# A change to a kernel

A Trainium2 kernel in Tile for eight cores. Each change is traced through the code before it is run; then its result is given, and at the end why.

## The inputs

From the reference program:

~~~python
D_MODEL = 2048
BATCH = 1
SEQ = 256
DEPTH = 2
D_CONV = D_MODEL // 2
CONV_WIDTH = 31
D_POOL = D_MODEL // 2
POOL_WINDOWS = (2, 4, 8, 16)
POOL_GROUP = D_POOL // len(POOL_WINDOWS)
D_SHORT = D_MODEL
SHORT_WIDTH = 3
D_FF = -(-8 * D_MODEL // (3 * 256)) * 256
N_EVEN = (DEPTH + 1) // 2
N_ODD = DEPTH // 2
EPS = 1e-6
kernel_name = 'hybrid_conformer_pool_shortconv_block'
_drawn_inputs = setup_float32
def setup_float32(seed: int = 0) -> dict:
    key = jax.random.key(0)
    ks = jax.random.split(key, 20)
    d = D_MODEL
    x = jax.random.normal(ks[0], (BATCH, SEQ, d), jnp.float32)
    mix_norm_e = 1.0 + 0.02 * jax.random.normal(ks[1], (N_EVEN, d), jnp.float32)
    w_in_e = _normal(ks[2], (N_EVEN, d, 2 * D_CONV + D_POOL), d)
    conv_w_e = _normal(ks[3], (N_EVEN, CONV_WIDTH, D_CONV), CONV_WIDTH)
    conv_b_e = 0.02 * jax.random.normal(ks[4], (N_EVEN, D_CONV), jnp.float32)
    ln_g_e = 1.0 + 0.02 * jax.random.normal(ks[5], (N_EVEN, D_CONV), jnp.float32)
    ln_b_e = 0.02 * jax.random.normal(ks[6], (N_EVEN, D_CONV), jnp.float32)
    w_pool_e = _normal(ks[7], (N_EVEN, len(POOL_WINDOWS), POOL_GROUP, POOL_GROUP), POOL_GROUP)
    pool_scale_e = 1.0 + 0.02 * jax.random.normal(ks[8], (N_EVEN, D_POOL), jnp.float32)
    w_out_e = _normal(ks[9], (N_EVEN, D_CONV + D_POOL, d), D_CONV + D_POOL)
    mix_norm_o = 1.0 + 0.02 * jax.random.normal(ks[10], (N_ODD, d), jnp.float32)
    w_in_o = _normal(ks[11], (N_ODD, d, 3 * D_SHORT), d)
    conv_w_o = _normal(ks[12], (N_ODD, SHORT_WIDTH, D_SHORT), SHORT_WIDTH)
    w_out_o = _normal(ks[13], (N_ODD, D_SHORT, d), D_SHORT)
    ffn_norm = 1.0 + 0.02 * jax.random.normal(ks[14], (DEPTH, d), jnp.float32)
    w_gate = _normal(ks[15], (DEPTH, d, D_FF), d)
    w_up = _normal(ks[16], (DEPTH, d, D_FF), d)
    w_down = _normal(ks[17], (DEPTH, D_FF, d), D_FF)
    final_norm = 1.0 + 0.02 * jax.random.normal(ks[18], (d,), jnp.float32)
    return {'x': x, 'mix_norm_e': mix_norm_e, 'w_in_e': w_in_e, 'conv_w_e': conv_w_e,
            'conv_b_e': conv_b_e, 'ln_g_e': ln_g_e, 'ln_b_e': ln_b_e, 'w_pool_e': w_pool_e,
            'pool_scale_e': pool_scale_e, 'w_out_e': w_out_e, 'mix_norm_o': mix_norm_o,
            'w_in_o': w_in_o, 'conv_w_o': conv_w_o, 'w_out_o': w_out_o, 'ffn_norm': ffn_norm,
            'w_gate': w_gate, 'w_up': w_up, 'w_down': w_down, 'final_norm': final_norm}
def setup_float32(seed=0):
    import zlib
    import numpy as np
    out = dict(_drawn_inputs(seed))
    spreads = {}
    factors = {'mix_norm_e': 2.921,
     'ln_g_e': 19.951,
     'ln_b_e': 21.259,
     'pool_scale_e': 4.055,
     'mix_norm_o': 2.696,
     'ffn_norm': 2.831,
     'final_norm': 8.082,
     'conv_b_e': 4.981}
    for name, (base, spread) in spreads.items():
        noise = np.random.default_rng([zlib.crc32(name.encode()), seed]).standard_normal(out[name].shape)
        drawn = base * np.exp(spread * noise) if base else spread * noise
        out[name] = __import__('jax').numpy.asarray(drawn.astype(out[name].dtype))
    for name, factor in factors.items():
        out[name] = (out[name] * factor).astype(out[name].dtype)
    return out
def setup_inputs():
    return {k: jnp.asarray(v).astype(jnp.bfloat16) for k, v in setup_float32(0).items()}
~~~

## The kernel

This version passes the check below.

~~~python
import numpy as np
import concourse.bass as bass
from concourse import mybir
BF = mybir.dt.bfloat16
F32 = mybir.dt.float32
ALU = mybir.AluOpType
ACT = mybir.ActivationFunctionType
S8 = ("core_a", "core_b", "hbm")
T = 128
EPS = 1e-6
def input_shard_spec():
    return {
        "conv_w_e": (None, None, S8),
        "conv_b_e": (None, S8),
        "ln_g_e": (None, S8),
        "ln_b_e": (None, S8),
        "w_pool_e": (None, ("core_a", "core_b"), None, "hbm"),
        "pool_scale_e": (None, S8),
        "w_out_e": (None, None, S8),
        "mix_norm_o": (None, S8),
        "conv_w_o": (None, None, S8),
        "w_out_o": (None, None, S8),
        "ffn_norm": (None, S8),
        "w_gate": (None, None, S8),
        "w_up": (None, None, S8),
        "w_down": (None, None, S8),
        "final_norm": (S8,),
    }
def _bands():
    t = np.arange(256)
    out = np.zeros((8, 128, 2, 256), np.float32)
    for r in range(8):
        w = (2, 4, 8, 16)[r // 2]
        cnt = np.minimum(t + 1, w).astype(np.float32)
        src, dst = t[:, None], t[None, :]
        b = ((src <= dst) & (src > dst - w)) / cnt[None, :] - (src == dst)
        out[r] = b.reshape(2, 128, 256).transpose(1, 0, 2)
    return out
def kernel(tc, ins, outs):
    nc = tc.nc
    out = outs[0]
    import ml_dtypes
    bands = nc.inline_tensor(_bands().astype(ml_dtypes.bfloat16), name="pool_bands")
    ident_d = nc.inline_tensor(np.eye(128).astype(ml_dtypes.bfloat16), name="ident_bf")
    pid = nc.sync.partition_id()
    pe_pid = nc.tensor.partition_id()
    I32 = mybir.dt.int32
    def rsqrt(pool, y, x, shape):
        t = pool.tile(shape, F32, name=f"rsq{shape[1]}")
        nc.vector.tensor_scalar(y.bitcast(I32), x.bitcast(I32), -0.5, float(0x5F376908), op0=ALU.mult, op1=ALU.add)
        for c in (1.5008789, 1.5000006):
            nc.vector.scalar_tensor_tensor(t[:], y, -0.5, y, op0=ALU.mult, op1=ALU.mult)
            nc.vector.tensor_tensor(t[:], t[:], x, op=ALU.mult)
            nc.vector.scalar_tensor_tensor(y, t[:], c, y, op0=ALU.add, op1=ALU.mult)
    loads = []
    window = [1 << 20]
    def wload(o, i, after=None):
        ins_ = nc.sync.dma_start(out=o, in_=i)
        if after is not None:
            tc.add_manual_dep(
                ins_.ins,
                after.ins.name,
                mybir.DependencyInfo(mybir.DependencyClass.Sync, mybir.DependencyReason.DATA),
                reason="hold weight loads behind an exchange",
            )
        size = 2 * int(np.prod(o.shape))
        ahead = size
        for prev, psize in reversed(loads):
            ahead += psize
            if ahead > window[0] + psize:
                tc.add_manual_dep(
                    ins_.ins,
                    prev.ins.name,
                    mybir.DependencyInfo(mybir.DependencyClass.Sync, mybir.DependencyReason.DATA),
                    reason="pace weight loads",
                )
                break
        loads.append((ins_, size))
        return ins_
    with (
        tc.sbuf_pool(name="keep", bufs=1) as keep,
        tc.sbuf_pool(name="tmp", bufs=2) as tmp,
        tc.psum_pool(name="psA", bufs=4) as psA,
        tc.psum_pool(name="psB", bufs=2) as psB,
        tc.psum_pool(name="psC", bufs=2) as psC,
    ):
        ident = keep.tile([128, 128], BF, name="ident")
        identf = keep.tile([128, 128], F32, name="identf")
        ones = keep.tile([128, 128], BF, name="ones")
        ones8s = keep.tile([8, 128], F32, name="ones8s")
        epst = keep.tile([128, 1], F32, name="epst")
        spinw = keep.tile([128, 128], BF, name="spinw")
        warm = keep.tile([128, 1], F32, name="warm")
        vec1 = keep.tile([128, 16], F32, name="vec1")
        vrow1 = keep.tile([16, 128], BF, name="vrow1")
        veca = keep.tile([128, 31], F32, name="veca")
        vrowa = keep.tile([31, 128], BF, name="vrowa")
        NV = 16
        vrow = keep.tile([NV, 128], BF, name="vrow")
        vec = keep.tile([128, NV], F32, name="vec")
        gfin = keep.tile([128, 256], BF, name="gfin")
        h = [keep.tile([128, 2, T], F32, name=f"h{s}") for s in range(2)]
        hg = [keep.tile([128, 2, T], F32, name=f"hg{s}") for s in range(2)]
        htok = [hg[s][:].rearrange("p j t -> p (j t)") for s in range(2)]
        statr = [keep.tile([8, 2 * T], F32, name=f"statr{s}") for s in range(2)]
        pr = [keep.tile([128, 8, T], BF, name=f"pr{s}") for s in range(2)]
        ar = [keep.tile([128, 8, T], BF, name=f"ar{s}") for s in range(2)]
        hr = [[keep.tile([128, 8, 2 * T], BF, name=f"hr0_{s}") for s in range(2)],
              [keep.tile([128, 8, 2 * T + 2], BF, name=f"hr1_{s}") for s in range(2)]]
        hr.append(hr[0])
        sr = [[keep.tile([128, 2 * T], BF, name=f"sr{l}_{s}") for s in range(2)] for l in range(3)]
        fsr = [keep.tile([128, 8, 2], F32, name=f"fsr{s}") for s in range(2)]
        g0r = [keep.tile([128, 8, 3 * T], BF, name=f"g0r{s}") for s in range(2)]
        g1r = [keep.tile([128, 8, 2 * T], BF, name=f"g1r{s}") for s in range(2)]
        ghr = [keep.tile([128, 4, T], BF, name=f"ghr{s}") for s in range(2)]
        yr = [[pr[s], ar[s]] for s in range(2)]
        fr = hr[1]
        shared = [*statr, *pr, *ar, *hr[0], *hr[1], *sr[0], *sr[1], *sr[2], *g0r, *g1r, *ghr, *fsr]
        gu0 = keep.tile([128, 16, 2, 384], BF, name="gu0")
        gu1 = keep.tile([128, 16, 2, 320], BF, name="gu1")
        wd = keep.tile([128, 8, 5, 256], BF, name="wd")
        wdh = keep.tile([128, 4, 256], BF, name="wdh")
        wo_e = keep.tile([128, 16, 256], BF, name="wo_e")
        sem_at = [0]
        NSEM = 30
        with tc.collective(
            replica_groups=[list(range(8))], shared_outs=[t[:] for t in shared], sems=NSEM
        ) as cc, tc.manual_schedule(engines={mybir.EngineType.PE, mybir.EngineType.Pool, mybir.EngineType.DVE, mybir.EngineType.Activation}):
            held = {}
            def bcast(dst, src, pattern, hold=None, flush=True, **kw):
                key = hold if hold is not None else "one"
                if key not in held:
                    held[key] = [cc.sems[sem_at[0]], 0, []]
                    sem_at[0] += 1
                g = held[key]
                g[1] += cc.remote_dma_broadcast_einops(dst, src, remote_sem=g[0], repeat=pattern, **kw)
                g[2].append(dst)
                if flush:
                    cc.wait_inc(g[0], g[1], acquire=g[2])
                    del held[key]
            with tc.sbuf_pool(name="early", bufs=1) as early:
                xt = [early.tile([128, 2048], BF, name=f"xt{s}") for s in range(2)]
                xT = [early.tile([128, 16, T], BF, name=f"xT{s}") for s in range(2)]
                diag = early.tile([128, 31, 128], BF, name="diag")
                wv = early.tile([128, 16, 128], BF, name="wv")
                wg = early.tile([128, 16, 128], BF, name="wg")
                wb = early.tile([128, 16, 256], BF, name="wb")
                wp = early.tile([128, 2, 128], BF, name="wp")
                band = early.tile([128, 2, 256], BF, name="band")
                aext = early.tile([128, 30 + 256], BF, name="aext")
                bt = [early.tile([128, 256], BF, name=f"bt{s}") for s in range(2)]
                x2 = ins["x"][0]
                win = ins["w_in_e"][0]
                def winsec(base):
                    return win[:, bass.ds(pid * 128 + base, 128)].rearrange("(k p) c -> p k c", p=128)
                sc, gp = nc.scalar, nc.gpsimd
                for q in range(2):
                    wload(xt[0][:, 1024 * q:1024 * q + 1024], x2[0:128, 1024 * q:1024 * q + 1024])
                sc.dma_start(out=ident[:], in_=ident_d[:])
                sc.dma_start(out=vrow1[:], in_=ins["mix_norm_e"][0].rearrange("(a b) -> a b", b=128))
                sc.dma_start(out=vrowa[:], in_=ins["conv_w_e"][0])
                nc.vector.memset(spinw[:], 0.0)
                nc.vector.memset(epst[:], EPS)
                nc.vector.memset(warm[:], 0.0)
                sc.activation(warm[:], warm[:], ACT.Sigmoid)
                gp.dma_start(out=vrow[0:1, :], in_=ins["conv_b_e"][:])
                gp.dma_start(out=vrow[1:2, :], in_=ins["ln_g_e"][:])
                gp.dma_start(out=vrow[2:3, :], in_=ins["ln_b_e"][:])
                gp.dma_start(out=vrow[3:4, :], in_=ins["pool_scale_e"][:])
                gp.dma_start(out=vrow[4:8, :], in_=ins["ffn_norm"].rearrange("l (a b) -> (l a) b", b=128))
                gp.dma_start(out=vrow[8:10, :], in_=ins["mix_norm_o"][0].rearrange("(a b) -> a b", b=128))
                gp.dma_start(out=vrow[10:16, :], in_=ins["conv_w_o"][0].rearrange("k (a b) -> (k a) b", b=128))
                wload(wg[:], winsec(1024))
                wload(wv[:], winsec(0))
                wload(xt[1][:], x2[128:256, :])
                wb_d = win[:, bass.ds((pid // 2) * 256 + 2048, 256)].rearrange("(k p) c -> p k c", p=128)
                for k0 in (0, 8):
                    wload(wb[:, k0:k0 + 8, :], wb_d[:, k0:k0 + 8, :])
                wload(band[:], bands[bass.ds(pid, 1)].rearrange("o p s t -> (o p) s t"))
                wload(wp[:], ins["w_pool_e"][0, 0].rearrange("(i p) c -> p i c", p=128))
                window[0] = 704 << 10
                woe = ins["w_out_e"][0].rearrange("(k p) c -> p k c", p=128)
                for k0 in (8, 12, 0, 4):
                    wload(wo_e[:, k0:k0 + 4, :], woe[:, k0:k0 + 4, :])
                KS = [*range(0, 16, 2), *range(1, 16, 2)]
                CHUNKS = ((0, 4), (4, 8), (8, 11), (11, 14), (14, 16))
                def kslice(k0, k1):
                    return slice(KS[k0], KS[k1 - 1] + 1, 2)
                def pieces(chunks):
                    return [(k, min(k + 2, k1)) for k0, k1 in chunks for k in range(k0, k1, 2)]
                def load_g0(l, chunks=CHUNKS, after=None):
                    g_ = ins["w_gate"][l].rearrange("(k p) c -> p k c", p=128)
                    u_ = ins["w_up"][l].rearrange("(k p) c -> p k c", p=128)
                    for k0, k1 in pieces(chunks):
                        ks = kslice(k0, k1)
                        wload(gu0[:, ks, 0, :], g_[:, ks, 0:384], after)
                        wload(gu0[:, ks, 1, :], u_[:, ks, 0:384], after)
                def load_g1(l, chunks, after=None):
                    g_ = ins["w_gate"][l].rearrange("(k p) c -> p k c", p=128)
                    u_ = ins["w_up"][l].rearrange("(k p) c -> p k c", p=128)
                    for k0, k1 in pieces(chunks):
                        ks = kslice(k0, k1)
                        wload(gu1[:, ks, 0, :], g_[:, ks, 384:704], after)
                        wload(gu1[:, ks, 1, :], u_[:, ks, 384:704], after)
                def load_d(l, after=None):
                    d_ = ins["w_down"][l]
                    for r in range(8):
                        for t0, t1 in ((0, 3), (3, 5)):
                            wload(wd[:, r, t0:t1, :], d_[704 * r + 128 * t0:704 * r + 128 * t1, :].rearrange("(t p) c -> p t c", p=128), after)
                    dh = d_.rearrange("(r q) c -> r q c", q=704)[:, 640:704, :]
                    for a in range(4):
                        wload(wdh[:, a, :], dh[:, 16 * a:16 * a + 16, :], after)
                window[0] = 1 << 20
                load_g0(0, CHUNKS[:1])
                window[0] = 704 << 10
                load_g0(0, CHUNKS[1:])
                load_g1(0, CHUNKS)
                window[0] = 1 << 20
                load_d(0)
                window[0] = 704 << 10
                nc.gpsimd.memset(ones[:], 1.0)
                nc.gpsimd.memset(ones8s[:], 1.0 / 1024)
                nc.gpsimd.memset(aext[:, 0:30], 0.0)
                for l in range(3):
                    for s in range(2):
                        nc.gpsimd.memset(sr[l][s][:], 0.0)
                wps = psC.tile([128, 128], F32, name="wps", tag="C")
                def spin(n):
                    for _ in range(n):
                        nc.tensor.matmul(wps[:], spinw[:], spinw[:], start=True, stop=True)
                spin(28)
                dg = [None, None]
                ssqs = [None, None]
                def xsq(s):
                    junk = xT[s][:].rearrange("p k t -> p (k t)")
                    ssq = ssqs[s] = tmp.tile([128, 2], F32, name="ssq")
                    nc.vector.scalar_tensor_tensor(junk[:, 0:1024], xt[s][:, 0:1024], 1.0, xt[s][:, 0:1024], op0=ALU.mult, op1=ALU.mult, accum_out=ssq[:, 0:1])
                    nc.scalar.activation(junk[:, 1024:2048], xt[s][:, 1024:2048], ACT.Square, accum_out=ssq[:, 1:2])
                def xrstd(s):
                    rst = tmp.tile([128, 1], F32, name="rst")
                    nc.vector.tensor_tensor(rst[:], ssqs[s][:, 0:1], ssqs[s][:, 1:2], op=ALU.add)
                    nc.vector.tensor_scalar(rst[:], rst[:], 1.0 / 2048, EPS, op0=ALU.mult, op1=ALU.add)
                    rsq = tmp.tile([128, 1], F32, name="rsq")
                    rsqrt(tmp, rsq[:], rst[:], [128, 1])
                    dg[s] = tmp.tile([128, 128], BF, name="dg")
                    nc.vector.tensor_scalar(dg[s][:], ident[:], rsq[:, 0:1], None, op0=ALU.mult)
                def xtrans(s, banks, on_dve):
                    for k4 in banks:
                        px = psA.tile([128, 4, T], F32, name="px", tag="A")
                        for i in range(4):
                            k = 4 * k4 + i
                            nc.tensor.matmul(px[:, i, :], xt[s][:, 128 * k:128 * k + 128], dg[s][:], start=True, stop=True)
                        if k4 in on_dve:
                            g4 = vec1[:, 4 * k4:4 * k4 + 4].unsqueeze(2).to_broadcast([128, 4, T])
                            nc.vector.tensor_tensor(xT[s][:, 4 * k4:4 * k4 + 4, :], px[:], g4, op=ALU.mult)
                        else:
                            for i in range(4):
                                k = 4 * k4 + i
                                nc.scalar.mul(xT[s][:, k, :], px[:, i, :], vec1[:, k:k + 1])
                def diags(ks, eng):
                    for k in ks:
                        if eng is nc.scalar:
                            eng.mul(diag[:, k, :], ident[:], veca[:, k:k + 1])
                        else:
                            eng.tensor_scalar(diag[:, k, :], ident[:], veca[:, k:k + 1], None, op0=ALU.mult)
                def xown():
                    pxo = psC.tile([128, 2, 2, T], BF, name="pxo", tag="C")
                    for s in range(2):
                        for j in range(2):
                            nc.tensor.transpose(pxo[:, s, j, :], xt[s][:, bass.ds(pe_pid * 256 + 128 * j, 128)], ident[:])
                    for s in range(2):
                        nc.scalar.copy(h[s][:], pxo[:, s])
                def xgain():
                    for s in range(2):
                        for j in range(2):
                            nc.vector.tensor_scalar(hg[s][:, j, :], h[s][:, j, :], gv[:, j:j + 1], None, op0=ALU.mult)
                def gate(s, mid=None):
                    pg = psB.tile([128, T], F32, name="pg", tag="B")
                    for k in range(16):
                        if k == 8 and mid is not None:
                            mid()
                        nc.tensor.matmul(pg[:], wg[:, k, :], xT[s][:, k, :], start=k == 0, stop=k == 15)
                    sg = tmp.tile([128, T], F32, name="sg")
                    nc.scalar.activation(sg[:], pg[:], ACT.Sigmoid)
                    return sg
                def val(s):
                    pv = psB.tile([128, T], F32, name="pv", tag="B")
                    for k in range(16):
                        nc.tensor.matmul(pv[:], wv[:, k, :], xT[s][:, k, :], start=k == 0, stop=k == 15)
                    return pv
                def glu(s, pv, sg):
                    nc.vector.tensor_tensor(aext[:, 30 + T * s:30 + T * s + T], pv[:], sg[:], op=ALU.mult)
                ac = [early.tile([128, T], F32, name=f"ac{s}") for s in range(2)]
                st = [early.tile([128, 2 * T], BF, name=f"st{s}") for s in range(2)]
                lnv = [{} for s in range(2)]
                def conv(s):
                    pc = psC.tile([128, T], F32, name="pc", tag="C")
                    for k in range(31):
                        nc.tensor.matmul(pc[:], diag[:, k, :], aext[:, T * s + k:T * s + k + T], start=k == 0, stop=k == 30)
                    nc.scalar.activation(st[s][:, 0:T], pc[:], ACT.Identity, bias=vec[:, 0:1])
                    nc.scalar.activation(st[s][:, T:2 * T], pc[:], ACT.Square, bias=vec[:, 0:1])
                    nc.vector.tensor_scalar(ac[s][:], pc[:], vec[:, 0:1], None, op0=ALU.add)
                def stats(s):
                    pst = psC.tile([128, 2 * T], F32, name="pst", tag="C")
                    for i in range(2):
                        nc.tensor.matmul(pst[:, T * i:T * i + T], ones[:], st[s][:, T * i:T * i + T], start=True, stop=True)
                    srow = tmp.tile([1, 2 * T], F32, name="srow")
                    nc.scalar.copy(srow[:], pst[0:1, :])
                    bcast(statr[s][:], srow[:], "R p f -> S (R p) f")
                def b_proj(s, mid=None):
                    pb = psB.tile([128, 256], F32, name="pb", tag="B")
                    for k in range(16):
                        if k == 8 and mid is not None:
                            mid()
                        nc.tensor.matmul(pb[:], xT[s][:, k, :], wb[:, k, :], start=k == 0, stop=k == 15)
                    nc.scalar.copy(bt[s][:], pb[:])
                def pool_a(s):
                    pp = psB.tile([128, 2, T], F32, name="pp", tag="B")
                    for i in range(2):
                        for s2 in range(s + 1):
                            nc.tensor.matmul(pp[:, i, :], bt[s2][:, 128 * i:128 * i + 128], band[:, s2, T * s:T * s + T], start=s2 == 0, stop=s2 == s)
                    pl = tmp.tile([128, 2, T], BF, name="pl")
                    nc.scalar.copy(pl[:], pp[:])
                    return pl
                def pool_b(s, pl):
                    pq = psB.tile([128, T], F32, name="pq", tag="B")
                    for i in range(2):
                        nc.tensor.matmul(pq[:], wp[:, i, :], pl[:, i, :], start=i == 0, stop=i == 1)
                    po = tmp.tile([128, T], BF, name="po")
                    nc.scalar.mul(po[:], pq[:], vec[:, 3:4])
                    bcast(pr[s][:], po[:], "R p f -> S p R f")
                def ln_m(s):
                    ps = psC.tile([128, 2 * T], F32, name="pls", tag="C")
                    nc.tensor.matmul(ps[:], ones8s[:], statr[s][:], start=True, stop=True)
                    return ps
                def ln_a(s, ps, m2=None):
                    if m2 is None:
                        m2 = tmp.tile([128, T], F32, name="m2")
                        nc.scalar.activation(m2[:], ps[:, 0:T], ACT.Square)
                    xc = tmp.tile([128, T], F32, name="xc")
                    nc.vector.tensor_tensor(xc[:], ac[s][:], ps[:, 0:T], op=ALU.subtract)
                    va = tmp.tile([128, T], F32, name="va")
                    nc.vector.tensor_tensor(va[:], ps[:, T:2 * T], m2[:], op=ALU.subtract)
                    nc.vector.tensor_scalar(va[:], va[:], 0.0, EPS, op0=ALU.max, op1=ALU.add)
                    sd = tmp.tile([128, T], F32, name="sd")
                    rsqrt(tmp, sd[:], va[:], [128, T])
                    return xc, sd
                def ln_b(s, xc, sd, mid=None):
                    nc.vector.tensor_tensor(xc[:], xc[:], sd[:], op=ALU.mult)
                    sg = tmp.tile([128, T], F32, name="sg2")
                    nc.scalar.activation(sg[:], xc[:], ACT.Sigmoid, scale=vec[:, 1:2], bias=vec[:, 2:3])
                    y = tmp.tile([128, T], F32, name="y")
                    nc.vector.tensor_scalar(y[:], xc[:], vec[:, 1:2], vec[:, 2:3], op0=ALU.mult, op1=ALU.add)
                    if mid is not None:
                        mid()
                    ao = tmp.tile([128, T], BF, name="ao")
                    nc.vector.tensor_tensor(ao[:], y[:], sg[:], op=ALU.mult)
                    bcast(ar[s][:], ao[:], "R p f -> S p R f")
                xsq(0)
                vps1 = psC.tile([128, 16], BF, name="vps1", tag="C")
                nc.tensor.transpose(vps1[:], vrow1[:], ident[0:16, 0:16])
                nc.scalar.copy(vec1[:], vps1[:])
                vpsa = psC.tile([128, 31], BF, name="vpsa", tag="C")
                nc.tensor.transpose(vpsa[:], vrowa[:], ident[0:31, 0:31])
                nc.scalar.copy(veca[:], vpsa[:])
                spin(14)
                xrstd(0)
                diags(range(0, 31, 3), nc.gpsimd)
                diags(range(1, 31, 3), nc.scalar)
                xtrans(0, range(4), (0, 2, 3))
                diags((2, 11, 20, 29), nc.scalar)
                diags((5, 8, 14, 17, 23, 26), nc.vector)
                sg0 = gate(0)
                pv0 = val(0)
                glu(0, pv0, sg0)
                vps = psC.tile([128, NV], BF, name="vps", tag="C")
                nc.tensor.transpose(vps[:], vrow[:], ident[0:NV, 0:NV])
                xsq(1)
                nc.vector.tensor_copy(vec[:], vps[:])
                sq2048 = float(np.sqrt(2048.0))
                gv = keep.tile([128, 6], F32, name="gv")
                xrstd(1)
                conv(0)
                nc.vector.tensor_scalar(gv[:], vec[:, 4:10], sq2048, None, op0=ALU.mult)
                stats(0)
                xtrans(1, (0, 1, 2), (0, 1))
                lnst = []
                def pls0():
                    ps = ln_m(0)
                    m2 = tmp.tile([128, T], F32, name="m2")
                    nc.scalar.activation(m2[:], ps[:, 0:T], ACT.Square)
                    xtrans(1, (3,), ())
                    lnst.extend(ln_a(0, ps, m2))
                b_proj(0, pls0)
                pl0 = pool_a(0)
                sg1 = gate(1, lambda: pool_b(0, pl0))
                pv1 = val(1)
                ln_b(0, *lnst)
                glu(1, pv1, sg1)
                xown()
                conv(1)
                xgain()
                nc.gpsimd.tensor_copy(identf[:], ident[:])
                GC = (0, 4, 2)
                sent = [None]
                def resid(s, po, l, split=False, mid=None):
                    hb = tmp.tile([128, 2, T], BF, name="hb")
                    for j in range(2):
                        p_ = po[j][:] if split else po[:, j, :]
                        sent[0] = nc.vector.scalar_tensor_tensor(hb[:, j, :], p_, gv[:, GC[l] + j:GC[l] + j + 1], hg[s][:, j, :], op0=ALU.mult, op1=ALU.add)
                        if split:
                            bcast(hr[l][s][:, :, T * j:T * j + T], hb[:, j, :], "R p f -> S p R f", hold=None if s == 0 else "hb", flush=s == 0 or j == 1)
                    if mid is not None:
                        mid()
                    if split:
                        for j in range(2):
                            nc.vector.tensor_tensor(h[s][:, j, :], h[s][:, j, :], po[j][:], op=ALU.add)
                    else:
                        bcast(hr[l][s][:, :, 0:2 * T], hb[:].rearrange("p j t -> p (j t)"), "R p f -> S p R f")
                        nc.vector.tensor_tensor(h[s][:], h[s][:], po[:], op=ALU.add)
                    hq = tmp.tile([128, 2, T], BF, name="hq", tag="hq")
                    nc.scalar.activation(hq[:], h[s][:], ACT.Square)
                    def send():
                        pss = psC.tile([128, T], F32, name="pss", tag="C")
                        for j in range(2):
                            nc.tensor.matmul(pss[:], ones[:], hq[:, j, :], start=j == 0, stop=j == 1)
                        srow = tmp.tile([1, 2 * T], BF, name="srow2")
                        nc.vector.tensor_copy(srow[:, 0:T], pss[0:1, :])
                        nc.vector.tensor_tensor(srow[:, T:2 * T], pss[0:1, :], srow[:, 0:T], op=ALU.subtract)
                        bcast(sr[l][s][0:8, :], srow[:], "R p f -> S (R p) f")
                        if l < 2:
                            for j in range(2):
                                nc.vector.tensor_scalar(hg[s][:, j, :], h[s][:, j, :], gv[:, GC[l + 1] + j:GC[l + 1] + j + 1], None, op0=ALU.mult)
                    return send
                def rnorm(l, s):
                    pr_ = psC.tile([128, T], F32, name="prn", tag="C")
                    for i in range(2):
                        nc.tensor.matmul(pr_[:], ones[:], sr[l][s][:, T * i:T * i + T], start=i == 0, stop=i == 1)
                    R = tmp.tile([128, T], F32, name="R")
                    vs = tmp.tile([128, T], F32, name="vs")
                    nc.vector.tensor_scalar(vs[:], pr_[:], 2048 * EPS, None, op0=ALU.add)
                    rsqrt(tmp, R[:], vs[:], [128, T])
                    return R
                def hk(l, s, k):
                    return hr[l][s][:, k // 2, T * (k % 2):T * (k % 2) + T]
                def bc3(R, n):
                    return R[:].unsqueeze(1).to_broadcast([128, n, T])
                def gu_group0(l, s, mid):
                    pg = psA.tile([128, 3, T], F32, name="pg0", tag="A")
                    pu = psA.tile([128, 3, T], F32, name="pu0", tag="A")
                    for q, (k0, k1) in enumerate(CHUNKS):
                        for i, ps in enumerate((pg, pu)):
                            for m in range(3):
                                for k in KS[k0:k1]:
                                    nc.tensor.matmul(ps[:, m, :], gu0[:, k, i, 128 * m:128 * m + 128], hk(l, s, k), start=k == 0 and m == 0, stop=k == 15 and m == 2)
                        for f in mid.get(q, ()):
                            f()
                    R = Rs[s]
                    gr = tmp.tile([128, 3, T], BF, name="gr")
                    nc.vector.tensor_tensor(gr[:], pg[:], bc3(R, 3), op=ALU.mult)
                    nc.scalar.activation(gr[:], gr[:], ACT.Silu)
                    ur = tmp.tile([128, 3, T], BF, name="ur")
                    nc.vector.tensor_tensor(ur[:], pu[:], bc3(R, 3), op=ALU.mult)
                    nc.vector.tensor_tensor(ur[:], ur[:], gr[:], op=ALU.mult)
                    bcast(g0r[s][:], ur[:].rearrange("p m t -> p (m t)"), "R p f -> S p R f", hold=s, flush=False)
                def gu_group1(l, s, R, mid={}):
                    pg = psA.tile([128, 3, T], F32, name="pg1", tag="A")
                    pu = psA.tile([128, 2, T], F32, name="pu1", tag="A")
                    for q, (k0, k1) in enumerate(CHUNKS):
                        for i, ps in enumerate((pg, pu)):
                            for m in range(2):
                                for k in KS[k0:k1]:
                                    nc.tensor.matmul(ps[:, m, :], gu1[:, k, i, 128 * m:128 * m + 128], hk(l, s, k), start=k == 0 and m == 0, stop=i == 1 and k == 15 and m == 1)
                        for f in mid.get(q, ()):
                            f()
                    for k in range(16):
                        for i in range(2):
                            nc.tensor.matmul(pg[64 * i:64 * i + 64, 2, :], gu1[:, k, i, 256:320], hk(l, s, k), start=False, stop=k == 15)
                    ur = tmp.tile([128, 2, T], BF, name="ur1")
                    nc.vector.tensor_tensor(ur[:], pu[:], bc3(R, 2), op=ALU.mult)
                    gr = tmp.tile([128, 3, T], BF, name="gr1")
                    gh = tmp.tile([64, T], BF, name="gh")
                    uh = tmp.tile([64, T], BF, name="uh")
                    nc.vector.tensor_tensor(gr[:, 0:2, :], pg[:, 0:2, :], bc3(R, 2), op=ALU.mult)
                    nc.scalar.activation(gr[:, 0:2, :], gr[:, 0:2, :], ACT.Silu)
                    nc.vector.tensor_tensor(gh[:], pg[0:64, 2, :], R[0:64, :], op=ALU.mult)
                    nc.scalar.activation(gh[:], gh[:], ACT.Silu)
                    nc.vector.tensor_tensor(uh[:], pg[64:128, 2, :], R[64:128, :], op=ALU.mult)
                    nc.vector.tensor_tensor(ur[:], ur[:], gr[:, 0:2, :], op=ALU.mult)
                    bcast(g1r[s][:], ur[:].rearrange("p m t -> p (m t)"), "R p f -> S p R f", hold=s, flush=False)
                    nc.vector.tensor_tensor(uh[:], uh[:], gh[:], op=ALU.mult)
                    bcast(ghr[s][:], uh[:], "R (a b) f -> S (R b) a f", sizes={"a": 4, "b": 16}, hold=s, flush=True)
                def ktiles(s):
                    g0 = [[(wd[:, r, t, :], g0r[s][:, r, T * t:T * t + T]) for t in range(3)] for r in range(8)]
                    g1 = [[(wd[:, r, 3 + t, :], g1r[s][:, r, T * t:T * t + T]) for t in range(2)] for r in range(8)]
                    if s == 0:
                        ks = [x for r in range(8) for x in g0[r] + g1[r]]
                    else:
                        ks = sum(g0, []) + sum(g1, [])
                    return ks + [(wdh[:, a, :], ghr[s][:, a, :]) for a in range(4)]
                Rs = [None, None]
                def mkR(l, s):
                    def f():
                        Rs[s] = rnorm(l, s)
                    return f
                def ffn_up(l, mid):
                    gu_group0(l, 0, mid)
                    gu_group0(l, 1, {1: [mkR(l, 1)]})
                    gu_group1(l, 0, Rs[0])
                    gu_group1(l, 1, Rs[1])
                pos = [[psA.tile([128, T], F32, name="poe0", tag="A") for _ in range(2)], None]
                po1 = None
                def wout_e(s, part, mid=None):
                    nonlocal po1
                    if pos[s] is None:
                        po1 = psB.tile([128, 2, T], F32, name="poe1", tag="B")
                        pos[s] = [po1[:, 0, :], po1[:, 1, :]]
                    for j in range(2):
                        if j == 1 and mid is not None:
                            mid()
                        for k in range(8):
                            if part == 0:
                                nc.tensor.matmul(pos[s][j][:], wo_e[:, 8 + k, 128 * j:128 * j + 128], pr[s][:, k, :], start=k == 0 and (s == 0 or j == 0), stop=False)
                            else:
                                nc.tensor.matmul(pos[s][j][:], wo_e[:, k, 128 * j:128 * j + 128], ar[s][:, k, :], start=False, stop=k == 7 and (s == 0 or j == 1))
                wout_e(0, 0, lambda: stats(1))
                wout_e(0, 1)
                snd0 = resid(0, pos[0], 0, split=True)
                held_m = []
                def mid1():
                    held_m.append(ln_m(1))
                    m2 = tmp.tile([128, T], F32, name="m2")
                    nc.scalar.activation(m2[:], held_m[0][:, 0:T], ACT.Square)
                    held_m.append(m2)
                    snd0()
                b_proj(1, mid1)
                pl1 = pool_a(1)
                ln1 = ln_a(1, *held_m)
                def first():
                    pool_b(1, pl1)
                    ln_b(1, *ln1)
                    nc.scalar.activation(warm[:], warm[:], ACT.Silu)
                snd1 = []
                def last():
                    wout_e(1, 1)
                    snd1.append(resid(1, po1, 0))
                gu_group0(0, 0, {0: [first], 1: [mkR(0, 0)], 2: [lambda: wout_e(1, 0)], 4: [last]})
            with tc.sbuf_pool(name="late", bufs=1, reuse_waits="tile") as late:
                wi = late.tile([128, 16, 3, 256], BF, name="wi")
                wo_o = late.tile([128, 16, 256], BF, name="wo_o")
                win_o = ins["w_in_o"][0]
                for sec in (1, 2, 0):
                    v_ = win_o[:, bass.ds(pid * 256 + 2048 * sec, 256)].rearrange("(k p) c -> p k c", p=128)
                    for q in range(8):
                        ks = slice(2 * q, 2 * q + 2)
                        wload(wi[:, ks, sec, :], v_[:, ks, :])
                woo = ins["w_out_o"][0].rearrange("(k p) c -> p k c", p=128)
                for q in range(8):
                    wload(wo_o[:, 2 * q:2 * q + 2, :], woo[:, 2 * q:2 * q + 2, :])
                gu_group1(0, 0, Rs[0], {1: [lambda: snd1[0]()]})
                gu_group0(0, 1, {2: [mkR(0, 1)]})
                gu_group1(0, 1, Rs[1])
                load_g0(1)
                snd = None
                for s in range(2):
                    po = psB.tile([128, 2, T], F32, name="pod", tag="B")
                    ks = ktiles(s)
                    for j in range(2):
                        for i, (w_, a_) in enumerate(ks):
                            nc.tensor.matmul(po[:, j, :], w_[:, 128 * j:128 * j + 128], a_, start=i == 0, stop=i == len(ks) - 1)
                        if j == 0 and snd is not None:
                            snd()
                    snd = resid(s, po, 1)
                cv = late.tile([128, 2, 2 + 256], F32, name="cv")
                nc.vector.memset(cv[:, :, 0:2], 0.0)
                def sec(s, n, js, ps, at=0):
                    for j in js:
                        for k in range(16):
                            nc.tensor.matmul(ps[:, j - at, :], wi[:, k, n, 128 * j:128 * j + 128], hk(1, s, k), start=k == 0, stop=k == 15)
                def conv_a(s, pv_, cr):
                    o0 = 2 + T * s
                    cys = []
                    for j in range(2):
                        nc.vector.tensor_tensor(cv[:, j, o0:o0 + T], pv_[j][:, 0, :], cr[:, j, :], op=ALU.mult)
                        cy = tmp.tile([128, T], F32, name="cy")
                        nc.scalar.mul(cy[:], cv[:, j, o0 - 2:o0 - 2 + T], vec[:, 10 + j:11 + j])
                        cys.append(cy)
                    return cys
                def conv_b(s, cys, R):
                    o0 = 2 + T * s
                    for tap in (1, 2):
                        for j, cy in enumerate(cys):
                            w_ = vec[:, 10 + 2 * tap + j:11 + 2 * tap + j]
                            nc.vector.scalar_tensor_tensor(cy[:], cv[:, j, o0 - 2 + tap:o0 - 2 + tap + T], w_, cy[:], op0=ALU.mult, op1=ALU.add)
                    for cy in cys:
                        nc.vector.tensor_tensor(cy[:], cy[:], R[:], op=ALU.mult)
                def wout_o(s, mid=None):
                    po = [psB.tile([128, T], F32, name="poo", tag="B") for _ in range(2)]
                    for j in range(2):
                        for k in range(16):
                            nc.tensor.matmul(po[j][:], wo_o[:, k, 128 * j:128 * j + 128], yr[s][k % 2][:, k // 2, :], start=k == 0, stop=k == 15)
                    return resid(s, po, 2, split=True, mid=mid)
                snd_o = [None, None]
                for s in range(2):
                    pcc = psA.tile([128, 2, T], F32, name="pcc", tag="A")
                    pv_ = [psA.tile([128, 1, T], F32, name="pvv", tag="A") for _ in range(2)]
                    sec(s, 1, (0,), pcc)
                    R = rnorm(1, s)
                    sec(s, 1, (1,), pcc)
                    R2 = tmp.tile([128, T], F32, name="R2")
                    nc.vector.tensor_tensor(R2[:], R[:], R[:], op=ALU.mult)
                    cr = tmp.tile([128, 2, T], F32, name="cr", tag="cr")
                    nc.vector.tensor_tensor(cr[:], pcc[:], bc3(R2, 2), op=ALU.mult)
                    if s == 0:
                        snd()
                    for j in range(2):
                        sec(s, 2, (j,), pv_[j], j)
                    cy = conv_a(s, pv_, cr)
                    if s == 1:
                        snd_o[0] = wout_o(0, lambda: conv_b(s, cy, R))
                    else:
                        conv_b(s, cy, R)
                    pb_ = [psA.tile([128, 1, T], F32, name="pbb0", tag="A"), psA.tile([128, 1, T], F32, name="pbb1", tag="A")]
                    yb = tmp.tile([128, 2, T], BF, name="yb")
                    for j in range(2):
                        sec(s, 0, (j,), pb_[j], j)
                        nc.vector.tensor_tensor(yb[:, j, :], pb_[j][:, 0, :], cy[j][:], op=ALU.mult)
                        bcast(yr[s][j][:], yb[:, j, :], "R p f -> S p R f", hold="y", flush=j == 1)
                def totok(s):
                    pt = psC.tile([128, 256], F32, name="pt", tag="C")
                    for j in range(2):
                        nc.tensor.transpose(pt[:, 128 * j:128 * j + 128], h[s][:, j, :], identf[:])
                    nc.scalar.copy(htok[s], pt[:])
                totok(0)
                load_g1(1, CHUNKS)
                window[0] = 1 << 20
                load_d(1)
                nc.sync.dma_start(out=gfin[:], in_=ins["final_norm"][:].partition_broadcast(128))
                def wout_1():
                    snd_o[1] = wout_o(1)
                ffn_up(2, {0: [snd_o[0]], 1: [wout_1], 2: [mkR(2, 0)], 3: [lambda: (snd_o[1](), totok(1))]})
                nc.scalar.activation(warm[:], warm[:], ACT.Sqrt)
                def finish(s, engs):
                    tot = tmp.tile([128, 1], F32, name="tot")
                    nc.vector.reduce_sum(tot[:], fsr[s][:], axis=mybir.AxisListType.XY)
                    nc.scalar.activation(tot[:], tot[:], ACT.Sqrt, scale=1.0 / 2048, bias=epst[:, 0:1])
                    tr = tmp.tile([128, 1], F32, name="tr")
                    nc.vector.reciprocal(tr[:], tot[:])
                    for q in range(4):
                        rs = slice(2 * q, 2 * q + 2)
                        nc.vector.tensor_scalar(fr[s][:, rs, 0:256], fr[s][:, rs, 0:256], tr[:, 0:1], None, op0=ALU.mult)
                        engs[q % len(engs)].dma_start(
                            out=out[0, T * s:T * s + T, 512 * q:512 * q + 512].rearrange("p (r c) -> p r c", c=256),
                            in_=fr[s][:, rs, 0:256],
                        )
                for s in range(2):
                    ks = ktiles(s)
                    fs = tmp.tile([128, 2], F32, name="fs")
                    for c, cs in enumerate((slice(0, 128), slice(128, 256)) if s == 0 else (slice(0, 176), slice(176, 256))):
                        w = cs.stop - cs.start
                        pf = psB.tile([128, w], F32, name="pf", tag="B")
                        for i, (w_, a_) in enumerate(ks):
                            nc.tensor.matmul(pf[:], a_, w_[:, cs], start=i == 0, stop=i == len(ks) - 1)
                        if s == 1 and c == 0:
                            finish(0, [nc.sync])
                        fin = tmp.tile([128, w], F32, name="fin", tag="cr")
                        nc.vector.tensor_tensor(fin[:], pf[:], htok[s][:, cs], op=ALU.add)
                        fq = tmp.tile([128, w], BF, name="fq", tag="hq")
                        nc.scalar.activation(fq[:], fin[:], ACT.Square, accum_out=fs[:, c:c + 1])
                        pay = tmp.tile([128, w], BF, name="pay")
                        nc.vector.tensor_tensor(pay[:], fin[:], gfin[:, cs], op=ALU.mult)
                        if c == 1:
                            bcast(fsr[s][:], fs[:], "R p f -> S p R f")
                        bcast(fr[s][:, :, cs], pay[:], "R p f -> S p R f", hold=s, flush=c == 1)
                finish(1, [nc.sync, nc.scalar])
~~~

## The check

Each version is built for the chip and then run in the instruction-level simulator with its race detector on. The run must end, and the outputs must be finite and agree with the reference within bounds. A version can fail by a data race, a semaphore race, a deadlock, NaN or inf, wrong values, a read of memory that it has not written, or a refusal by the build. The simulator fills memory that was never written with NaN and refuses most reads of bytes that still belong to an earlier tile. Tile gives a tile its slot at its first write; tiles of one tag take their slots in the order in which the code first writes them, while other ready work may be reordered; a deadlock over slots is found when the kernel is built. The race detector takes semaphore waits and drains, with what follows from them, as order. Queue order serves between TensorE's matmuls and transposes, except in the row-tile case below; on another engine it does not order a compute instruction's write after an earlier compute instruction's read, whatever the distance. It also counts as data races, when nothing orders them, two engines on one PSUM bank and 32-partition quadrant, reads included; two matmuls from different row tiles of one tiling mode into one bank and quadrant; and two Pool instructions in which different Q7 cores both read or both write the same 16 partitions, the cores being counted from each operand's start partition. A wait on an engine's compute instruction covers its earlier compute instructions. Most reads of SBUF or PSUM bytes last written under another tensor's name are refused, padding included.

## Change 1, to the kernel above

~~~diff
--- before.py
+++ after.py
@@ -87,7 +87,7 @@
         ident = keep.tile([128, 128], BF, name="ident")
         identf = keep.tile([128, 128], F32, name="identf")
         ones = keep.tile([128, 128], BF, name="ones")
-        ones8s = keep.tile([8, 128], F32, name="ones8s")
+        ones8s = keep.tile([16, 128], BF, name="ones8s")
         epst = keep.tile([128, 1], F32, name="epst")
         spinw = keep.tile([128, 128], BF, name="spinw")
         warm = keep.tile([128, 1], F32, name="warm")
@@ -102,13 +102,13 @@
         h = [keep.tile([128, 2, T], F32, name=f"h{s}") for s in range(2)]
         hg = [keep.tile([128, 2, T], F32, name=f"hg{s}") for s in range(2)]
         htok = [hg[s][:].rearrange("p j t -> p (j t)") for s in range(2)]
-        statr = [keep.tile([8, 2 * T], F32, name=f"statr{s}") for s in range(2)]
+        statr = [keep.tile([16, 2 * T], BF, name=f"statr{s}") for s in range(2)]
         pr = [keep.tile([128, 8, T], BF, name=f"pr{s}") for s in range(2)]
         ar = [keep.tile([128, 8, T], BF, name=f"ar{s}") for s in range(2)]
         hr = [[keep.tile([128, 8, 2 * T], BF, name=f"hr0_{s}") for s in range(2)],
               [keep.tile([128, 8, 2 * T + 2], BF, name=f"hr1_{s}") for s in range(2)]]
         hr.append(hr[0])
-        sr = [[keep.tile([128, 2 * T], BF, name=f"sr{l}_{s}") for s in range(2)] for l in range(3)]
+        sr = [[keep.tile([128, T], BF, name=f"sr{l}_{s}") for s in range(2)] for l in range(3)]
         fsr = [keep.tile([128, 8, 2], F32, name=f"fsr{s}") for s in range(2)]
         g0r = [keep.tile([128, 8, 3 * T], BF, name=f"g0r{s}") for s in range(2)]
         g1r = [keep.tile([128, 8, 2 * T], BF, name=f"g1r{s}") for s in range(2)]
@@ -221,9 +221,8 @@
                 nc.gpsimd.memset(ones[:], 1.0)
                 nc.gpsimd.memset(ones8s[:], 1.0 / 1024)
                 nc.gpsimd.memset(aext[:, 0:30], 0.0)
-                for l in range(3):
-                    for s in range(2):
-                        nc.gpsimd.memset(sr[l][s][:], 0.0)
+                for t_ in (*sr[0], *sr[1], *sr[2]):
+                    nc.gpsimd.memset(t_[:], 0.0)
                 wps = psC.tile([128, 128], F32, name="wps", tag="C")
                 def spin(n):
                     for _ in range(n):
@@ -304,9 +303,10 @@
                     pst = psC.tile([128, 2 * T], F32, name="pst", tag="C")
                     for i in range(2):
                         nc.tensor.matmul(pst[:, T * i:T * i + T], ones[:], st[s][:, T * i:T * i + T], start=True, stop=True)
-                    srow = tmp.tile([1, 2 * T], F32, name="srow")
-                    nc.scalar.copy(srow[:], pst[0:1, :])
-                    bcast(statr[s][:], srow[:], "R p f -> S (R p) f")
+                    srow = tmp.tile([1, 2, 2 * T], BF, name="srow")
+                    nc.scalar.copy(srow[:, 0, :], pst[0:1, :])
+                    nc.vector.tensor_tensor(srow[:, 1, :], pst[0:1, :], srow[:, 0, :], op=ALU.subtract)
+                    bcast(statr[s][:], srow[:].rearrange("p i f -> p (i f)"), "R p (i f) -> S (i R p) f", sizes={"i": 2})
                 def b_proj(s, mid=None):
                     pb = psB.tile([128, 256], F32, name="pb", tag="B")
                     for k in range(16):
@@ -427,15 +427,14 @@
                         srow = tmp.tile([1, 2 * T], BF, name="srow2")
                         nc.vector.tensor_copy(srow[:, 0:T], pss[0:1, :])
                         nc.vector.tensor_tensor(srow[:, T:2 * T], pss[0:1, :], srow[:, 0:T], op=ALU.subtract)
-                        bcast(sr[l][s][0:8, :], srow[:], "R p f -> S (R p) f")
+                        bcast(sr[l][s][0:16, :], srow[:], "R p (i f) -> S (i R p) f", sizes={"i": 2})
                         if l < 2:
                             for j in range(2):
                                 nc.vector.tensor_scalar(hg[s][:, j, :], h[s][:, j, :], gv[:, GC[l + 1] + j:GC[l + 1] + j + 1], None, op0=ALU.mult)
                     return send
                 def rnorm(l, s):
                     pr_ = psC.tile([128, T], F32, name="prn", tag="C")
-                    for i in range(2):
-                        nc.tensor.matmul(pr_[:], ones[:], sr[l][s][:, T * i:T * i + T], start=i == 0, stop=i == 1)
+                    nc.tensor.matmul(pr_[:], ones[:], sr[l][s][:], start=True, stop=True)
                     R = tmp.tile([128, T], F32, name="R")
                     vs = tmp.tile([128, T], F32, name="vs")
                     nc.vector.tensor_scalar(vs[:], pr_[:], 2048 * EPS, None, op0=ALU.add)
@@ -534,17 +533,17 @@
                     held_m.append(m2)
                     snd0()
                 b_proj(1, mid1)
-                pl1 = pool_a(1)
                 ln1 = ln_a(1, *held_m)
                 def first():
-                    pool_b(1, pl1)
+                    pool_b(1, pl1[0])
                     ln_b(1, *ln1)
                     nc.scalar.activation(warm[:], warm[:], ACT.Silu)
                 snd1 = []
                 def last():
                     wout_e(1, 1)
                     snd1.append(resid(1, po1, 0))
-                gu_group0(0, 0, {0: [first], 1: [mkR(0, 0)], 2: [lambda: wout_e(1, 0)], 4: [last]})
+                pl1 = []
+                gu_group0(0, 0, {0: [lambda: pl1.append(pool_a(1))], 1: [first, mkR(0, 0)], 2: [lambda: wout_e(1, 0)], 4: [last]})
             with tc.sbuf_pool(name="late", bufs=1, reuse_waits="tile") as late:
                 wi = late.tile([128, 16, 3, 256], BF, name="wi")
                 wo_o = late.tile([128, 16, 256], BF, name="wo_o")
~~~

### Trace

1. Hunks in order.
 - `ones8s` goes from [8,128] F32 to [16,128] BF.
 - `statr` goes from [8,256] F32 to [16,256] BF; `sr` goes from [128,256] BF to [128,128] BF.
 - The memset loop over `sr` is rewritten.
 - `stats` builds a [1,2,256] BF `srow` from one ScalarE copy and one VectorE subtract, and broadcasts it with a new pattern.
 - `send` broadcasts `srow2` into `sr[l][s][0:16,:]` with the same new pattern.
 - `rnorm` does one matmul (tag C) instead of two.
 - `pool_a(1)` (tag B) moves from before `ln_a(1)` to chunk 0 of `gu_group0(0, 0)`; `first` moves from chunk 0 to chunk 1, ahead of `mkR(0,0)`.

2. Space. Per partition `statr` goes from 1024 to 512 bytes, each `sr` from 512 to 256, and `ones8s` from 512 to 256. `srow` stays at 1024 bytes (512 BF elements against 256 F32). Every size falls or is equal.

3. Memset loop. `(*sr[0], *sr[1], *sr[2])` visits sr0_0, sr0_1, sr1_0, sr1_1, sr2_0, sr2_1, the old order, and clears all 128 partitions of [128,128]. Can a peer's send into `sr` land before this core's memset? The Pool queue runs these memsets before `diags(range(0, 31, 3), nc.gpsimd)`. `conv(0)` reads those diagonals, so its wait on Pool covers the earlier memsets. `stats(0)` sends only after `conv(0)`, and a peer's `sr` send follows `ln_m(0)`, `ln_b(0)` and `wout_e(0, 1)`, which need this core's sends. The chain is still printed in full.

4. `stats`, operand legality. `nc.scalar.copy(srow[:, 0, :], pst[0:1, :])` reads [1,256] F32 from PSUM and writes BF to SBUF. The subtract takes `pst[0:1, :]` (PSUM) and `srow[:, 0, :]` (SBUF), so it has one PSUM tensor input, and VectorE allows one. Both start at partition 0. ScalarE and VectorE both read the `pst` bank. Can those reads collide? The subtract reads the bytes the copy writes, so Tile makes VectorE wait for the copy's completion. The two reads cannot overlap.

5. The pattern `"R p (i f) -> S (i R p) f"` with i=2. Source: p=1, (i f)=512, so f=256. Destination: 2·8·1=16 partitions by 256, which matches `statr[s][:]`. Core R=0 writes rows 0 and 8; R=3 writes rows 3 and 11; R=7 writes rows 7 and 15. All 16 rows are written, none twice. For `send`: the source is [1,256], i=2, f=128, and the destination `sr[l][s][0:16, :]` is [16,128]. That also matches.

6. Can a DMA express this? For one sender the destination is two rows, eight partitions apart, and the source is two runs in one partition. The Trainium skill's page on DMA warns that an SBUF-side pattern must take partitions from dim 0, since later partition steps mis-address. Here i can be the leading destination dimension because p has size 1: [8 rows, 2], [1, f]. On the source side i is a step within the row, which is legal in any later dimension. So a correct pattern exists. The helper's lowering is not printed; its existing use, `"R (a b) f -> S (R b) a f"` with `sizes`, already splits a dimension and permutes across partition and free axes. Nothing printed shows the new form going wrong.

7. Semaphores. `g[1] += cc.remote_dma_broadcast_einops(...)` takes its count from the helper. The number and order of `bcast` calls is the same: snd0's `sr`, pool_b's `pr[1]`, ln_b's `ar[1]`, resid's `hr`. `sem_at` therefore advances as before.

8. `ln_m`: `ones8s` is [16,128] BF and `statr` [16,256] BF, so K is 16 on both and the dtypes agree. Output is [128,256] F32, 1024 bytes, one bank. 1/1024 is exact in bf16. Does splitting lose precision? hi plus lo keeps about 16 bits of each core's sum, while the summed inputs `st` are themselves bf16. In `va` the cancellation E[x²]−m² sees a relative error near 2⁻¹⁷, far below that of the inputs. Values stay right.

9. `rnorm`: `ones` [128,128] against `sr` [128,128]. Rows 0..7 hold hi, rows 8..15 lo, rows 16..127 zero, so one matmul with `start=True, stop=True` sums hi+lo over the eight cores. The old code summed the same parts in two matmuls. Rows 16 and above hold the memset's zeros under `sr`'s own name.

10. Moved `pool_a(1)`. Is `pl1` defined in time? `pl1 = []` stands before `gu_group0` is called. Chunk 0 ends with the append; chunk 1 ends with `first`, which reads `pl1[0]`. The name resolves.

11. Tag B order: pb (b_proj 1), pp, pq, poe1 at chunk 2, identical to before. With two slots, pq takes the slot of pb, already copied to `bt[1]`; poe1 takes that of pp, copied to `pl`. Tag C order: pls, pss (snd0), prn; `ln_a(1)` still reads pls before prn is needed. Tag A: two poe0 plus pg0 and pu0 fill four slots; the moved calls use no A tile.

12. Does the interleaving spoil an open accumulation? pg0 and pu0 hold open groups while pp, pq and prn are written with start flags. A tag-B or tag-C tile occupies its own 2 KiB bank, so those starts clear bits only there.

13. Deadlock. PE now runs chunk 0, pp, chunk 1, pq, prn, chunk 2, then `wout_e(1, 0)`, which waits for `pr[1]`. That exchange needs pq on every core, issued before this wait. `ar[1]` is sent at chunk 1 and read at chunk 4. ScalarE order remains bt copy, pl copy, po, sigmoid, silu; VectorE order remains ln_a, ln_b, rnorm. `bt[1]`, `band` and `wp` belong to `early`, which is still open. No wait points at a later instruction of its own core's chain.

14. tmp lifetimes: `xc` and `sd` from `ln_a(1)` survive until `ln_b(1)` at chunk 1 with no intervening tile of those tags; `pl` has two slots for two uses.

15. Weighing: no fault was met. The riskiest access is the two-row write into `statr` and `sr`; its shapes close through `"S (i R p) f"` covering exactly 16 rows, with i able to lead. Some doubt stays with the helper's unprinted lowering. The forecast is that the version will pass.

Verdict before the run: it passes the check (chance of passing: 83 in 100).

### Result

The version passed the check.

## Why change 1 passed

A near version failed with a data race:

~~~text
concourse.bass_interp.WorkerRaceCondition: Worker process crashed during simulation: 1 (exit code 1), 2 (exit code 1), 3 (exit code 1), 4 (exit code 1), 5 (exit code 1), 6 (exit code 1), 7 (exit code 1), 8 (exit code 1)
Worker 1 raised bass_rust.RaceCondition: Multi-core race on statr0_131: prior op issued by core 0, current op issued by core 2 (detected on core 0)
WRITE(statr0_131) without proper synchronization with prior op WRITE(statr0_131) which is core 0 Pool instruction #15, but this WRITE is only synchronized with core 0 Pool instructions through #4.
[cut]
~~~

From that version to this one:

~~~diff
--- before.py
+++ after.py
@@ -88,5 +88,5 @@
         identf = keep.tile([128, 128], F32, name="identf")
         ones = keep.tile([128, 128], BF, name="ones")
-        ones8s = keep.tile([128, 128], BF, name="ones8s")
+        ones8s = keep.tile([16, 128], BF, name="ones8s")
         epst = keep.tile([128, 1], F32, name="epst")
         spinw = keep.tile([128, 128], BF, name="spinw")
@@ -103,5 +103,5 @@
         hg = [keep.tile([128, 2, T], F32, name=f"hg{s}") for s in range(2)]
         htok = [hg[s][:].rearrange("p j t -> p (j t)") for s in range(2)]
-        statr = [keep.tile([128, 2 * T], BF, name=f"statr{s}") for s in range(2)]
+        statr = [keep.tile([16, 2 * T], BF, name=f"statr{s}") for s in range(2)]
         pr = [keep.tile([128, 8, T], BF, name=f"pr{s}") for s in range(2)]
         ar = [keep.tile([128, 8, T], BF, name=f"ar{s}") for s in range(2)]
@@ -222,5 +222,5 @@
                 nc.gpsimd.memset(ones8s[:], 1.0 / 1024)
                 nc.gpsimd.memset(aext[:, 0:30], 0.0)
-                for t_ in (*statr, *sr[0], *sr[1], *sr[2]):
+                for t_ in (*sr[0], *sr[1], *sr[2]):
                     nc.gpsimd.memset(t_[:], 0.0)
                 wps = psC.tile([128, 128], F32, name="wps", tag="C")
@@ -307,5 +307,5 @@
                     nc.scalar.copy(srow[:, 0, :], pst[0:1, :])
                     nc.vector.tensor_tensor(srow[:, 1, :], pst[0:1, :], srow[:, 0, :], op=ALU.subtract)
-                    bcast(statr[s][0:16, :], srow[:].rearrange("p i f -> p (i f)"), "R p (i f) -> S (i R p) f", sizes={"i": 2})
+                    bcast(statr[s][:], srow[:].rearrange("p i f -> p (i f)"), "R p (i f) -> S (i R p) f", sizes={"i": 2})
                 def b_proj(s, mid=None):
                     pb = psB.tile([128, 256], F32, name="pb", tag="B")
~~~

The easiest place to break was a receive buffer that its own core also writes. In the near version `for t_ in (*statr, *sr[0], *sr[1], *sr[2])` had Pool clear `statr`, since the matmul then read all 128 rows.

The first push into `statr[0]` is a peer's `stats(0)`, which depends on no send that this core makes after the memset. Nothing orders it after this core's memset. The message says this: core 2's write to `statr0_131` is synchronized with core 0's Pool only through #4, while the earlier write is #15. That is the memset: any push by core 0 itself follows at least 22 Pool instructions (11 memsets and 11 `diag` writes). The rule, from the message, is that a remote write must be ordered after a prior local write of the same bytes.

This version shrinks `statr` and `ones8s` to 16 rows, and `"R p (i f) -> S (i R p) f"` fills rows R and 8+R from each core, 16 in all. No memset is needed, and `(*sr[0], *sr[1], *sr[2])` omits `statr`.

The `sr` memsets stay safe. A peer's first `sr` send needs `wout_e(0, 1)`, which reads every core's `ar[0]`. That comes after `conv(0)`, which reads Pool's `diag` tiles, issued after the memsets.

The trace in hindsight. The forecast was right. Steps 3 and 5 decided it: step 3 orders the `sr` memsets before any peer's send, and step 5 counts all 16 `statr` rows as written, which is why no clear is needed. Step 3 put the question to `sr` alone, and step 15 ranked the DMA pattern as riskiest; the near run shows that clearing a buffer which peers push early was the sharper risk. Step 6 rested on the helper's unprinted lowering. The pass settles that doubt for the build and the simulator: the two-row write builds and the values agree. No chip run is shown.

To carry over. When a buffer that peers push into gains a local memset, check that each peer's first push depends on something this core sends only after a wait that covers that memset, as `conv(0)`'s wait on Pool does here for the `sr` memsets; otherwise one cure is to size the buffer and its matmul to exactly the rows the pushes fill.
